# Prologue rework: the first quarter's input norm taken from transposed x, early staging of the first two weights, and the per-layer embedding of quarter 1 moved into the tail loop

A Trainium2 kernel in Tile, reviewed for correctness before it was run.

## The reference

~~~python
import jax, jax.numpy as jnp
from jax import lax
import numpy as np
D_MODEL = 1024
BATCH = 1
SEQ = 2048
DEPTH = 1
PLE_DIM = 256
MIX_WIDTH = D_MODEL
GDN_WIDTH = MIX_WIDTH // 2
HGRN_WIDTH = MIX_WIDTH - GDN_WIDTH
HEAD_DIM = 128
GDN_HEADS = GDN_WIDTH // HEAD_DIM
HGRN_HEADS = HGRN_WIDTH // HEAD_DIM
CONV_WIDTH = 4
GDN_CHUNK = 64
HGRN_CHUNK = 16
D_FF = 4 * D_MODEL
EPS = 1e-6
OFF_GDN_QKV = 0
OFF_GDN_Z = OFF_GDN_QKV + 3 * GDN_WIDTH
OFF_GDN_A = OFF_GDN_Z + GDN_WIDTH
OFF_GDN_B = OFF_GDN_A + GDN_HEADS
OFF_HG_F = OFF_GDN_B + GDN_HEADS
OFF_HG_I = OFF_HG_F + HGRN_WIDTH
OFF_HG_Q = OFF_HG_I + HGRN_WIDTH
OFF_HG_G = OFF_HG_Q + HGRN_WIDTH
IN_COLS = OFF_HG_G + HGRN_WIDTH
kernel_name = 'hymba_gdn_hgrn2_sandwich_ple'
def rms_norm(x, w):
    xf = x.astype(jnp.float32)
    xf = xf * lax.rsqrt(jnp.mean(xf * xf, axis=-1, keepdims=True) + EPS)
    return (xf * w.astype(jnp.float32)).astype(x.dtype)
def gated_head_norm(o, w, z):
    o = o * lax.rsqrt(jnp.mean(o * o, axis=-1, keepdims=True) + EPS)
    return o * w.astype(jnp.float32) * jax.nn.silu(z)
def l2norm(t):
    return t * lax.rsqrt(jnp.sum(t * t, axis=-1, keepdims=True) + EPS)
def causal_depthwise_conv(x, w):
    k_w = w.shape[0]
    xp = jnp.pad(x, ((0, 0), (k_w - 1, 0), (0, 0)))
    return lax.conv_general_dilated(xp, w[:, None, :], window_strides=(1,), padding='VALID',
                                    dimension_numbers=('NWC', 'WIO', 'NWC'),
                                    feature_group_count=x.shape[-1])
def gated_delta_rule_chunked(q, k, v, g, beta):
    bsz, t_len, nh, dk = q.shape
    dv = v.shape[-1]
    c = GDN_CHUNK
    n = t_len // c
    q = q * (dk ** -0.5)
    q, k, v = (t.transpose(0, 2, 1, 3).reshape(bsz, nh, n, c, t.shape[-1]) for t in (q, k, v))
    g, beta = (t.transpose(0, 2, 1).reshape(bsz, nh, n, c) for t in (g, beta))
    gc = jnp.cumsum(g, axis=-1)
    causal = jnp.tril(jnp.ones((c, c), bool))
    strict = jnp.tril(jnp.ones((c, c), bool), -1)
    decay = jnp.exp(jnp.where(causal, gc[..., :, None] - gc[..., None, :], -jnp.inf))
    k_beta = k * beta[..., None]
    v_beta = v * beta[..., None]
    lmat = jnp.einsum('bhncd,bhnsd->bhncs', k_beta, k) * decay
    a_mat = jnp.eye(c, dtype=jnp.float32) + jnp.where(strict, lmat, 0.0)
    solve = lambda rhs: lax.linalg.triangular_solve(a_mat, rhs, left_side=True, lower=True,
                                                    unit_diagonal=True)
    u = solve(v_beta)
    w = solve(k_beta * jnp.exp(gc)[..., None])
    qk = jnp.einsum('bhncd,bhnsd->bhncs', q, k) * decay
    qg = q * jnp.exp(gc)[..., None]
    k_tail = k * jnp.exp(gc[..., -1:] - gc)[..., None]
    chunk_decay = jnp.exp(gc[..., -1])
    xs = tuple(jnp.moveaxis(t, 2, 0) for t in (u, w, qk, qg, k_tail, chunk_decay))
    def step(s, inp):
        u_n, w_n, qk_n, qg_n, kt_n, cd_n = inp
        v_new = u_n - jnp.einsum('bhcd,bhde->bhce', w_n, s)
        o = jnp.einsum('bhcd,bhde->bhce', qg_n, s) + jnp.einsum('bhcs,bhse->bhce', qk_n, v_new)
        s = s * cd_n[..., None, None] + jnp.einsum('bhcd,bhce->bhde', kt_n, v_new)
        return s, o
    s0 = jnp.zeros((bsz, nh, dk, dv), jnp.float32)
    _, o = lax.scan(step, s0, xs)
    return o.transpose(1, 0, 3, 2, 4).reshape(bsz, t_len, nh, dv)
def hgrn2_chunked(q, k, v, log_f):
    bsz, t_len, nh, dk = q.shape
    dv = v.shape[-1]
    c = HGRN_CHUNK
    n = t_len // c
    to_chunks = lambda t: jnp.moveaxis(t.reshape(bsz, n, c, nh, t.shape[-1]), 1, 0)
    bc = jnp.cumsum(to_chunks(log_f), axis=2)
    causal = jnp.tril(jnp.ones((c, c), bool))[None, :, :, None, None]
    def step(s, inp):
        q_n, k_n, v_n, b_n = inp
        pair = jnp.exp(jnp.where(causal, b_n[:, :, None] - b_n[:, None, :], -jnp.inf))
        att = jnp.einsum('bihd,bjhd,bijhd->bhij', q_n, k_n, pair)
        o = jnp.einsum('bhij,bjhe->bihe', att, v_n) + jnp.einsum('bihd,bhde->bihe', q_n * jnp.exp(b_n), s)
        b_last = b_n[:, -1]
        s = s * jnp.exp(b_last)[..., None] + jnp.einsum('bjhd,bjhe->bhde',
                                                         k_n * jnp.exp(b_last[:, None] - b_n), v_n)
        return s, o
    s0 = jnp.zeros((bsz, nh, dk, dv), jnp.float32)
    _, o = lax.scan(step, s0, (to_chunks(q), to_chunks(k), to_chunks(v), bc))
    return jnp.moveaxis(o, 0, 1).reshape(bsz, t_len, nh, dv)
def setup_inputs(seed: int = 0) -> dict:
    key = jax.random.key(seed)
    ks = jax.random.split(key, 20)
    f32 = jnp.float32
    nrm = lambda k, shape, scale: scale * jax.random.normal(k, shape, f32)
    gain = lambda k, shape: 1.0 + 0.02 * jax.random.normal(k, shape, f32)
    return {
        'x': jax.random.normal(ks[0], (BATCH, SEQ, D_MODEL), f32),
        'p': jax.random.normal(ks[1], (DEPTH, BATCH, SEQ, PLE_DIM), f32),
        'pre_mix_norm': gain(ks[2], (DEPTH, D_MODEL)),
        'w_in': nrm(ks[3], (DEPTH, D_MODEL, IN_COLS), D_MODEL ** -0.5),
        'gdn_conv': nrm(ks[4], (DEPTH, CONV_WIDTH, 3 * GDN_WIDTH), CONV_WIDTH ** -0.5),
        'gdn_a_log': jnp.log(jax.random.uniform(ks[5], (DEPTH, GDN_HEADS), f32, 1.0, 16.0)),
        'gdn_dt_bias': nrm(ks[6], (DEPTH, GDN_HEADS), 0.1),
        'gdn_norm': gain(ks[7], (DEPTH, HEAD_DIM)),
        'hgrn_lb_logits': nrm(ks[8], (DEPTH, HGRN_WIDTH), 1.0),
        'hgrn_norm': gain(ks[9], (DEPTH, HEAD_DIM)),
        'w_out': nrm(ks[10], (DEPTH, MIX_WIDTH, D_MODEL), MIX_WIDTH ** -0.5),
        'post_mix_norm': gain(ks[11], (DEPTH, D_MODEL)),
        'pre_mlp_norm': gain(ks[12], (DEPTH, D_MODEL)),
        'w_mlp_up': nrm(ks[13], (DEPTH, D_MODEL, D_FF), D_MODEL ** -0.5),
        'w_mlp_down': nrm(ks[14], (DEPTH, D_FF, D_MODEL), D_FF ** -0.5),
        'post_mlp_norm': gain(ks[15], (DEPTH, D_MODEL)),
        'w_ple_proj': nrm(ks[16], (DEPTH, PLE_DIM, D_MODEL), PLE_DIM ** -0.5),
        'ple_norm': gain(ks[17], (DEPTH, D_MODEL)),
        'w_ple_gate': nrm(ks[18], (DEPTH, D_MODEL, D_MODEL), D_MODEL ** -0.5),
    }
def reference(x, p, pre_mix_norm, w_in, gdn_conv, gdn_a_log, gdn_dt_bias, gdn_norm,
              hgrn_lb_logits, hgrn_norm, w_out, post_mix_norm, pre_mlp_norm, w_mlp_up,
              w_mlp_down, post_mlp_norm, w_ple_proj, ple_norm, w_ple_gate):
    f32 = jnp.float32
    bsz, t_len, _ = x.shape
    lb_cum = jnp.cumsum(jax.nn.softmax(hgrn_lb_logits.astype(f32), axis=0), axis=0)
    lower_bounds = lb_cum - lb_cum[0:1]
    h = x
    for i in range(DEPTH):
        hn = rms_norm(h, pre_mix_norm[i])
        proj = jnp.einsum('btd,dc->btc', hn, w_in[i]).astype(f32)
        qkv = proj[..., OFF_GDN_QKV:OFF_GDN_Z]
        z_gdn = proj[..., OFF_GDN_Z:OFF_GDN_A].reshape(bsz, t_len, GDN_HEADS, HEAD_DIM)
        a_gdn = proj[..., OFF_GDN_A:OFF_GDN_B]
        b_gdn = proj[..., OFF_GDN_B:OFF_HG_F]
        f_pre = proj[..., OFF_HG_F:OFF_HG_I].reshape(bsz, t_len, HGRN_HEADS, HEAD_DIM)
        i_hg = proj[..., OFF_HG_I:OFF_HG_Q].reshape(bsz, t_len, HGRN_HEADS, HEAD_DIM)
        q_hg = proj[..., OFF_HG_Q:OFF_HG_G].reshape(bsz, t_len, HGRN_HEADS, HEAD_DIM)
        g_hg = proj[..., OFF_HG_G:IN_COLS].reshape(bsz, t_len, HGRN_HEADS, HEAD_DIM)
        qkv = jax.nn.silu(causal_depthwise_conv(qkv, gdn_conv[i].astype(f32)))
        q_a, k_a, v_a = jnp.split(qkv, 3, axis=-1)
        q_a = l2norm(q_a.reshape(bsz, t_len, GDN_HEADS, HEAD_DIM))
        k_a = l2norm(k_a.reshape(bsz, t_len, GDN_HEADS, HEAD_DIM))
        v_a = v_a.reshape(bsz, t_len, GDN_HEADS, HEAD_DIM)
        beta = jax.nn.sigmoid(b_gdn)
        g_dec = -jnp.exp(gdn_a_log[i].astype(f32)) * jax.nn.softplus(a_gdn + gdn_dt_bias[i].astype(f32))
        o_a = gated_delta_rule_chunked(q_a, k_a, v_a, g_dec, beta)
        o_a = gated_head_norm(o_a, gdn_norm[i], z_gdn)
        lb = lower_bounds[i].reshape(HGRN_HEADS, HEAD_DIM)
        log_f = jnp.logaddexp(jax.nn.log_sigmoid(f_pre), jnp.log(lb) + jax.nn.log_sigmoid(-f_pre))
        k_b = (1.0 - lb) * jax.nn.sigmoid(-f_pre)
        o_b = hgrn2_chunked(jax.nn.silu(q_hg), k_b, i_hg, log_f)
        o_b = gated_head_norm(o_b, hgrn_norm[i], g_hg)
        mix = jnp.concatenate([o_a.reshape(bsz, t_len, GDN_WIDTH),
                               o_b.reshape(bsz, t_len, HGRN_WIDTH)], axis=-1).astype(h.dtype)
        mix_out = jnp.einsum('btc,cd->btd', mix, w_out[i])
        h = h + rms_norm(mix_out, post_mix_norm[i])
        u = jnp.einsum('btd,df->btf', rms_norm(h, pre_mlp_norm[i]), w_mlp_up[i])
        y = jnp.einsum('btf,fd->btd', jnp.square(jax.nn.relu(u)), w_mlp_down[i])
        h = h + rms_norm(y, post_mlp_norm[i])
        e = rms_norm(jnp.einsum('bte,ed->btd', p[i], w_ple_proj[i]), ple_norm[i])
        gate = jax.nn.sigmoid(jnp.einsum('btd,de->bte', h, w_ple_gate[i]))
        h = h + e * gate
    return h
_drawn_inputs = setup_inputs
def setup_inputs(seed=0):
    import zlib
    import numpy as np
    out = dict(_drawn_inputs(seed))
    spreads = {}
    factors = {'gdn_a_log': 4.188,
     'gdn_dt_bias': 8.0,
     'gdn_norm': 21.2,
     'hgrn_norm': 15.867,
     'post_mix_norm': 10.544,
     'pre_mlp_norm': 14.339,
     'post_mlp_norm': 18.501,
     'ple_norm': 36.394}
    for name, (base, spread) in spreads.items():
        noise = np.random.default_rng([zlib.crc32(name.encode()), seed]).standard_normal(out[name].shape)
        drawn = base * np.exp(spread * noise) if base else spread * noise
        out[name] = __import__('jax').numpy.asarray(drawn.astype(out[name].dtype))
    for name, factor in factors.items():
        out[name] = (out[name] * factor).astype(out[name].dtype)
    return out
~~~

## The kernel before

This version passed the check below.

Parts that the change does not touch are left out, as marked.

~~~python
from contextlib import ExitStack
from functools import partial
import numpy as np
import concourse.bass as bass
import concourse.tile as tile
from concourse import mybir
from concourse._compat import with_exitstack
F32 = mybir.dt.float32
F32R = mybir.dt.float32r
BF16 = mybir.dt.bfloat16
U32 = mybir.dt.uint32
AF = mybir.ActivationFunctionType
ALU = mybir.AluOpType
AX = mybir.AxisListType
PSUM = bass.MemoryType.PSUM
DRAM = bass.MemoryType.DRAM
P = 128
T = 2048
D = 1024
KD = D // P
QT = 512
NQ = T // QT
NC = QT // P
FF = 4096
PLE = 256
EPS = 1e-6
LEVELS = (1, 2, 4, 8, 16, 32, 64)
SB = 32
NB = P // SB
GR = P // (NC * NB)
GC = SB // GR
R_PREMIX, R_POSTMIX, R_PREMLP, R_POSTMLP, R_PLE = 0, 8, 16, 24, 32
R_GNORM, R_HNORM, R_LB, R_CONV = 40, 41, 42, 46
N_ROWS = R_CONV + 48
C_IDENT, C_NEG, C_UNIT, C_MASK = 0, 1, 2, 3
N_CONST = C_MASK + 2 * len(LEVELS)
OUT_STEPS = (1, 5) + tuple(range(7, 15)) + (15, 25)
MLP_STEPS = (1, 5) + tuple(range(7, 25, 2))
A_STEPS = ((3, 6, 7, 9, 10, 12, 14, 16, 17, 18, 19, 20, 21, 22, 24, 26, 28, 30, 32, 34, 36)
           + tuple(range(38, 50)) + (50, 52, 54, 55, 57, 59))
I_STEPS = (22,)
B_STEPS = (24, 27, 30, 32, 34, 36, 38, 40, 42, 43, 44, 45, 46, 48, 50, 51, 53, 55)
A_LAST = A_STEPS[:14] + (24, 25, 27, 28, 29, 30, 31) + tuple(range(32, 44)) + (44, 46, 48, 49, 51, 53)
B_LAST = (24, 26, 27, 28, 29, 30, 31, 32, 33, 34, 35, 36, 37, 39, 41, 42, 44, 46)
LAST = 44
# ... lines 46 to 58 left out
def trunk(ctx, tc, x, xT, pT, vecs, w_in, w_ab, gdn_a_log, gdn_dt_bias, w_out, w_up, w_down,
          w_ple, w_gate, consts, out):
    nc = tc.nc
    V, S, G, PE = nc.vector, nc.scalar, nc.gpsimd, nc.tensor
    cp = ctx.enter_context(tc.tile_pool(name="cp", bufs=1))
    ra = ctx.enter_context(tc.tile_pool(name="ra", bufs=10))
    wctx = ctx.enter_context(ExitStack())
    wp = wctx.enter_context(tc.tile_pool(name="wp", bufs=3, side="right"))
    st = ctx.enter_context(tc.tile_pool(name="st", bufs=2))
    sm = ctx.enter_context(tc.tile_pool(name="sm", bufs=3))
    dr = ctx.enter_context(tc.tile_pool(name="dr", bufs=1, space=DRAM))
    pm = ctx.enter_context(tc.tile_pool(name="pm", bufs=2, space=PSUM))
    pp = ctx.enter_context(tc.tile_pool(name="pp", bufs=4, space=PSUM))
    ph = pp
    po = ctx.enter_context(tc.tile_pool(name="po", bufs=2, space=PSUM))
    def bank(name, pool=None):
        return (pool or pm).tile([P, QT], F32, tag="ps", name=name)
    def blk(c):
        return slice(c * P, (c + 1) * P)
    mixers = ctx.enter_context(ExitStack())
    cm = mixers.enter_context(tc.tile_pool(name="cm", bufs=1))
    cst = cm.tile([P, N_CONST, P], F32, name="cst")
    rows = cp.tile([N_ROWS, P], F32, name="rows")
    dec = cp.tile([4, 2], F32, name="dec")
# ... lines 83 to 88 left out
    cols = cp.tile([P, N_ROWS], F32, name="cols")
    gate_w = cp.tile([P, 2], F32, name="gate_w")
    ple_w = cp.tile([P, KD], F32, name="ple_w")
    def col(r):
        return cols[:, r : r + 1]
    lg = cols[:, R_LB : R_LB + 4]
    lb = cp.tile([P, 4], F32, name="lb")
    lb1 = cp.tile([P, 4], F32, name="lb1")
    ha = cp.tile([P, 4], F32, name="ha")
    hna = cp.tile([P, 4], F32, name="hna")
    hb = cp.tile([P, 4], F32, name="hb")
    nexpa = cp.tile([4, 1], F32, name="nexpa")
# ... lines 101 to 116 left out
    mhalf = cp.tile([P, NC], F32, name="mhalf")
    V.memset(mhalf, -0.5)
    one = cm.tile([P, P], F32, name="one")
    ones = cp.tile([P, P], F32R, name="ones")
    V.memset(one, 1.0)
    V.tensor_copy(ones, one)
    def rsqrt(v):
        G.tensor_tensor(v, v, mhalf, ALU.pow)
    def split(t, eng, raw):
        S.activation(t[:, 0], raw, AF.Copy)
        eng.tensor_tensor(t[:, 1], raw, t[:, 0], ALU.subtract)
    def weights(name, src, k=KD):
        w = wp.tile([P, 2, k, P], F32R, tag="whl", name=f"w_{name}")
        raw = wp.tile([P, k, P], F32, tag="raw", name=f"raw_{name}", bufs=2)
# ... lines 131 to 134 left out
    def keep(key, w):
        c = dr.tile([P, 2 * KD * P], F32, name=f"cache_{key}")
        nc.sync.dma_start(c, w.bitcast(F32).rearrange("p h k n -> p (h k n)"))
        cached[key] = c
    def reload(key, name):
        w = wp.tile([P, 2, KD, P], F32R, tag="whl", name=f"w_{name}")
# ... lines 141 to 151 left out
    def operand(pool, src, name, scale=None, rsb=None, raw=None, stage=None):
        if raw is None:
            raw = stage.tile([P, QT], F32, tag="ld", name=f"raw_{name}", bufs=2)
            nc.sync.dma_start(raw, src)
        if scale is not None:
            V.scalar_tensor_tensor(raw, raw, scale, rsb, ALU.mult, ALU.mult)
        t = pool.tile([P, 2, QT], F32R, tag="ring", name=name)
        split(t, V, raw)
        return t
    def plain(t):
# ... lines 162 to 165 left out
    def squares(acc, src, k, name, eng=V):
        if acc is None:
            acc = st.tile([P, QT], F32, tag="acc", name=f"acc_{name}", bufs=3)
            S.activation(acc, src, AF.Square)
        else:
            sq = st.tile([P, QT], F32, tag="sq", name=f"sq_{name}_{k}", bufs=1)
            S.activation(sq, src, AF.Square)
            eng.tensor_tensor(acc, acc, sq, ALU.add)
        return acc
    def spread(m, name):
        rd = dr.tile([1, QT], F32, name=f"rd_{name}")
        nc.sync.dma_start(rd.rearrange("o (p n) -> (o p) n", n=NC), m)
        return rd
    def spread_load(rd, name, pool=None, tag="rsb", bufs=2):
        rsb = (pool or st).tile([P, QT], F32, tag=tag, name=f"rsb_{name}", bufs=bufs)
        nc.sync.dma_start(rsb, rd.broadcast_to([P, QT]))
        return rsb
    def row_norm(acc, scale, eps, name):
        out = []
        for _ in norm_steps(acc, scale, eps, name, out.append):
            pass
        return out[0]
    def tok(q):
        return slice(q * QT, (q + 1) * QT)
    mixd = [[dr.tile([P, QT], F32, name=f"mixd{q}_{k}") for k in range(KD)] for q in range(NQ)]
    h1d = [[dr.tile([P, QT], F32, name=f"h1d{q}_{k}") for k in range(KD)] for q in range(NQ)]
    h2d = [[dr.tile([P, QT], F32, name=f"h2d{q}_{k}") for k in range(KD)] for q in range(NQ)]
    ed = [[dr.tile([P, QT], F32, name=f"ed{q}_{k}") for k in range(KD)] for q in range(NQ)]
    ple_r = [None] * NQ
    def norm_steps(acc, scale, eps, name, done, pool=None):
        hl = st.tile([P, 2, QT], F32R, tag="hl", name=f"hl_{name}", bufs=1)
        split(hl, V, acc)
        yield
        ps = bank(f"nrm_{name}", pool or pp)
        PE.matmul(ps, ones, hl[:, 0, :], start=True, stop=False)
        PE.matmul(ps, ones, hl[:, 1, :], start=False, stop=True)
        row = acc[0:1, :]
        S.activation(row, ps[0:1, :], AF.Copy)
        sd = dr.tile([1, QT], F32, name=f"sd_{name}")
        nc.sync.dma_start(sd, row)
        yield
        m = sm.tile([P, NC], F32, tag="m", name=f"m_{name}")
        nc.sync.dma_start(m, sd.rearrange("o (p n) -> (o p) n", n=NC))
        V.tensor_scalar(m, m, scale, eps, ALU.mult, ALU.add)
        rsqrt(m)
        yield
        rd = dr.tile([1, QT], F32, name=f"rd_{name}")
        nc.sync.dma_start(rd.rearrange("o (p n) -> (o p) n", n=NC), m)
        done(rd)
    def stage_ple(i, name):
        raw = wp.tile([P, KD, P], F32, tag="raw", name=f"raw_{name}", bufs=2)
        nc.sync.dma_start(raw.rearrange("p (d k) n -> p d k n", k=2),
                          w_ple[4 * i : 4 * i + 4].rearrange("d p k n -> p d k n"))
        def ready(eng):
            w = wp.tile([P, 2, KD, P], F32R, tag="whl", name=f"w_{name}")
            for half in range(2):
                sl = slice(half * KD // 2, (half + 1) * KD // 2)
                split(w[:, :, sl], eng, raw[:, sl])
            return w
        return ready
    def embed_tile(q, d, w, pt, accs, pool, bufs):
        ps = bank(f"mme_{q}_{d}")
        project(ps, w[:, :, 2 * (d % 4) : 2 * (d % 4) + 2], pt)
        e = pool.tile([P, QT], F32, tag="ld", name=f"e{q}_{d}", bufs=bufs)
        S.activation(e, ps, AF.Copy)
        accs[q] = squares(accs[q], ps, d, f"e{q}")
        return lambda: nc.sync.dma_start(ed[q][d], e)
    ctx.enter_context(tc.manual_schedule(engines={mybir.EngineType.PE}))
    x_r, xts, accs = {}, {0: []}, {0: None, 1: None}
    turn, second = [0], []
    def next_pool():
        turn[0] += 1
        return ra if (turn[0] - 1) % 28 < 10 else second[0]
    xin = {}
    def mix_operands(q):
        xin[q] = []
        for k in range(KD):
            t = next_pool().tile([P, 2, QT], F32R, tag="ring", name=f"mixT{q}_{k}")
            nc.sync.dma_start(plain(t), mixd[q][k])
            split_in_place(t)
            xin[q].append(t)
            yield
    clock, agenda = [0], {}
    def tick():
        for gen in agenda.pop(clock[0], ()):
            next(gen, None)
        clock[0] += 1
    with ExitStack() as ectx:
        es = ectx.enter_context(tc.tile_pool(name="es", bufs=1))
        with tc.manual_schedule(engines={mybir.EngineType.SP}):
            ple0 = stage_ple(0, "plea0")
            praw = [es.tile([P, 2, QT], F32, name=f"praw{q}") for q in range(2)]
            nc.sync.dma_start(praw[0], pT[:, tok(0)].rearrange("(k p) t -> p k t", p=P))
            rows4 = x[tok(0), :].rearrange("(p c) d -> p c d", c=NC)
            xs = es.tile([P, NC, D], F32, name="xs")
            for c in range(0, NC, 2):
                nc.sync.dma_start(xs[:, c : c + 2], rows4[:, c : c + 2])
            nc.sync.dma_start(ident, consts[:, C_IDENT])
            nc.sync.dma_start(rows, vecs)
            nc.sync.dma_start(dec[:, 0:1], gdn_a_log.rearrange("o h -> h o"))
            nc.sync.dma_start(dec[:, 1:2], gdn_dt_bias.rearrange("o h -> h o"))
            nc.sync.dma_start(praw[1], pT[:, tok(1)].rearrange("(k p) t -> p k t", p=P))
            ple1 = stage_ple(1, "plea1")
            xraw = es.tile([P, KD, QT], F32, name="xraw")
            for k in range(0, KD, 2):
                nc.sync.dma_start(xraw[:, k : k + 2],
                                  xT[k * P : (k + 2) * P, tok(0)].rearrange("(k p) t -> p k t", p=P))
            nc.sync.dma_start(cst[:, C_NEG:], consts[:, C_NEG:])
            ple = [ple0(V), None]
            pts = [[operand(ra, None, f"pT{q}_{k}", raw=praw[q][:, k]) for k in range(2)] for q in range(1)]
            ss = sm.tile([P, NC], F32, tag="ss", name="ss_x0")
            for c in range(NC):
                S.activation(xs[:, c], xs[:, c], AF.Square, accum_out=ss[:, c : c + 1])
            V.tensor_scalar(ss, ss, 1.0 / D, EPS, ALU.mult, ALU.add)
            rsqrt(ss)
            stores = []
            for d in range(4):
                stores.append(embed_tile(0, d, ple[0], pts[0], accs, es, 6))
                if d == 1:
                    vectors()
            pts.append([operand(ra, None, f"pT1_{k}", raw=praw[1][:, k]) for k in range(2)])
            ple[1] = ple1(V)
            x_r[0] = spread(ss, "x0")
            rsb = spread_load(x_r[0], "x0")
            for d, q in [(d, 1) for d in range(4)] + [(d, q) for d in range(4, KD) for q in range(2)]:
                stores.append(embed_tile(q, d, ple[d // 4], pts[q], accs, es, 6))
                stores.pop(0)()
                if len(xts[0]) < KD:
                    k = len(xts[0])
                    xts[0].append(operand(ra, None, f"xt0_{k}", col(R_PREMIX + k), rsb, raw=xraw[:, k]))
            for f in stores:
                f()
    with mixers as mctx:
        mp = mctx.enter_context(tc.tile_pool(name="mp", bufs=1))
        m2 = mctx.enter_context(tc.tile_pool(name="m2", bufs=2))
        def flat(t):
            return t.rearrange("p a b -> p (a b)")
        def mt(name, tag, bufs=1, shape=(P, NC, P)):
            return mp.tile(list(shape), F32, tag=tag, name=name, bufs=bufs)
        hist = mp.tile([P, 12, 3], F32, name="hist")
        bound = mp.tile([P, 12, 3], F32, name="bound")
        V.memset(bound, 0.0)
        um = {lev: mp.tile([P, NC, P], F32, name=f"um{lev}") for lev in (5, 6)}
# ... lines 309 to 311 left out
        for h in range(8):
            s0 = mp.tile([P, P], F32, tag=f"S{h}", name=f"S{h}_0", bufs=2)
            V.memset(s0, 0.0)
            state[h] = s0
        def x_scale(q):
            ss2 = sm.tile([P, 2, NC], F32, tag="ss2", name=f"ss2_x{q}")
            rows4 = x[tok(q), :].rearrange("(p c) d -> p c d", c=NC)
            for c in range(NC):
                for a in range(2):
                    t = m2.tile([P, QT], F32, tag="ld", name=f"xs{q}_{c}_{a}", bufs=2)
                    nc.sync.dma_start(t, rows4[:, c, a * QT : (a + 1) * QT])
                    S.activation(t, t, AF.Square, accum_out=ss2[:, a, c : c + 1])
                    yield
            ss = sm.tile([P, NC], F32, tag="ss", name=f"ss_x{q}")
            V.tensor_tensor(ss, ss2[:, 0, :], ss2[:, 1, :], ALU.add)
            V.tensor_scalar(ss, ss, 1.0 / D, EPS, ALU.mult, ALU.add)
            rsqrt(ss)
            yield
            x_r[q] = spread(ss, f"x{q}")
        def stage(name, src, k=KD):
            raw = wp.tile([P, k, P], F32, tag="raw", name=f"raw_{name}", bufs=2)
            nc.sync.dma_start(raw, src)
            def ready():
                w = wp.tile([P, 2, k, P], F32R, tag="whl", name=f"w_{name}")
                split(w, G, raw)
                return w
            return ready
        def decays(ps, q):
            gb = mt(f"gb_{q}", "gb", 1, (36, QT))
            sp = m2.tile([4, QT], F32, tag="tmp", name=f"sp_{q}")
            se = m2.tile([4, QT], F32, tag="th", name=f"se_{q}")
            S.activation(sp, ps[0:4, :], AF.Identity, bias=dec[:, 1:2])
            V.memset(gb, 0.0)
            S.activation(gb[32:36, :], ps[32:36, :], AF.Tanh, scale=0.5)
            V.tensor_scalar(gb[32:36, :], gb[32:36, :], 0.5, 0.5, ALU.mult, ALU.add)
            V.scalar_tensor_tensor(se, sp, -1.0, sp, ALU.mult, ALU.max)
            S.activation(se, se, AF.Exp, scale=-1.0)
            S.activation(se, se, AF.Ln, bias=1.0)
            V.scalar_tensor_tensor(sp, sp, 0.0, se, ALU.max, ALU.add)
            V.tensor_scalar(sp, sp, nexpa, None, ALU.mult)
            for c in range(NC):
                V.tensor_tensor_scan(gb[0:4, blk(c)], one[0:4, :], sp[:, blk(c)], 0.0, ALU.mult, ALU.add)
            gd = dr.tile([4, QT], F32, name=f"gd{q}")
            decay[q] = [gd, None]
            yield
            nc.sync.dma_start(gd, gb[0:4, :])
            yield
            ps = bank(f"ps_gb_{q}", ph)
            for c in range(NC):
                PE.transpose(ps[:, c * 36 : (c + 1) * 36], gb[:, blk(c)], ident[:36, :36])
            gcol = sm.tile([P, NC, 36], F32, tag="gcol", name=f"gcol_{q}", bufs=2)
            V.tensor_copy(gcol.rearrange("p c n -> p (c n)"), ps[:, : NC * 36])
            decay[q][1] = gcol
        def silu2(dst, src, name):
            th = m2.tile([P, QT], F32, tag="th", name=f"th_{name}")
            S.activation(th, src, AF.Tanh, scale=0.5)
            V.scalar_tensor_tensor(dst, th, 1.0, src, ALU.add, ALU.mult)
        def boundary():
            w = cols[:, R_CONV : R_CONV + 36].rearrange("p (t j) -> p t j", t=3)
            V.tensor_tensor(bound, hist, w[:, 0, :, None].broadcast_to([P, 12, 3]), ALU.mult)
            for tap, n in ((1, 2), (2, 1)):
                t = sm.tile([P, 12, n], F32, tag="bt", name=f"bt{tap}", bufs=1)
                V.tensor_tensor(t, hist[:, :, tap:], w[:, tap, :, None].broadcast_to([P, 12, n]), ALU.mult)
                V.tensor_tensor(bound[:, :, :n], bound[:, :, :n], t, ALU.add)
        def conv_silu(ps, j, name, tag, bufs):
            acc = m2.tile([P, QT], F32, tag="tmp", name=f"acc_{name}")
            S.activation(acc, ps, AF.Copy, scale=col(R_CONV + 36 + j))
            for tap in range(3):
                w, d = col(R_CONV + tap * 12 + j), 3 - tap
                V.scalar_tensor_tensor(acc[:, d:], ps[:, : QT - d], w, acc[:, d:], ALU.mult, ALU.add)
            V.tensor_tensor(acc[:, :3], acc[:, :3], bound[:, j, :], ALU.add)
            S.activation(hist[:, j, :], ps[:, QT - 3 :], AF.Copy)
            y = m2.tile([P, QT], F32, tag=tag, name=f"y_{name}", bufs=bufs)
            silu2(y, acc, name)
            return y
        def turned(src, name, pool=None):
            ps = bank(f"t_{name}", pool)
            for c in range(NC):
                PE.transpose(ps[:, blk(c)], src[:, blk(c)], ident)
            return ps
        def gate(ps, n, name):
            th = m2.tile([P, QT], F32, tag="th", name=f"th_{name}")
            zt = m2.tile([P, QT], F32, tag="zt", name=f"zt_{name}", bufs=4)
            S.activation(th, ps, AF.Tanh, scale=0.5)
            S.activation(zt, ps, AF.Copy, scale=gate_w[:, n : n + 1])
            V.scalar_tensor_tensor(zt, th, 1.0, zt, ALU.add, ALU.mult)
            return zt
        def finish(q, h, pso, zt, extra, eps, n):
            og = st.tile([P, QT], F32, tag="late", name=f"og_{n}")
            sq = st.tile([P, QT], F32, tag="acc", name=f"osq_{n}", bufs=3)
# ... lines 402 to 412 left out
        def gdn_mixer(q, h, live):
# ... lines 414 to 420 left out
            cd = sm.tile([P, NC], F32, tag="cd", name=f"cd_{n}")
            tail = sm.tile([P, NC], F32, tag="tail", name=f"tail_{n}")
# ... lines 423 to 433 left out
            ssk = sm.tile([P, NC], F32, tag="ssk", name=f"ssk_{n}")
            rk = sm.tile([P, NC], F32, tag="rk", name=f"rk_{n}")
            cc = sm.tile([P, NC], F32, tag="cc", name=f"cc_{n}")
            ncc = sm.tile([P, NC], F32, tag="ncc", name=f"ncc_{n}")
            inv = sm.tile([P, NC], F32, tag="inv", name=f"inv_{n}")
            psk = turned(kT, f"k{n}", pp)
            ktail = mt(f"kt_{n}", "ktail", 2)
            for c in range(NC):
                junk = m2.tile([P, P], BF16, tag="jk", name=f"jk_{n}_{c}")
# ... lines 443 to 454 left out
            q2 = m2.tile([P, QT], F32, tag="q2", name=f"q2_{n}")
# ... lines 456 to 475 left out
            ud = dr.tile([NC, NB, SB, SB], F32, name=f"ud_{n}")
# ... lines 477 to 492 left out
            xd = dr.tile([NC, NB, SB, SB], F32, name=f"xd_{n}")
# ... lines 494 to 503 left out
            for lev in (5, 6):
# ... lines 505 to 511 left out
                pt = m2.tile([P, NC, P], F32, tag="pt", name=f"pt_{n}_{lev}", bufs=1)
# ... lines 513 to 531 left out
            for c in range(NC):
# ... lines 533 to 535 left out
                r = m2.tile([P, P], F32, tag="r", name=f"r_{n}_{c}", bufs=1)
# ... lines 537 to 540 left out
                w = m2.tile([P, P], F32, tag="w", name=f"w_{n}_{c}")
# ... lines 542 to 545 left out
                s2 = mp.tile([P, P], F32, tag=f"S{h}", name=f"S_{n}_{c}", bufs=2)
# ... lines 547 to 552 left out
        def hgrn_mixer(q, h, live):
# ... lines 554 to 609 left out
            for c in range(NC):
# ... lines 611 to 613 left out
                s2 = mp.tile([P, P], F32, tag=f"S{4 + h}", name=f"S_{n}_{c}", bufs=2)
# ... lines 615 to 628 left out
        def to_f(ps, q, h, g, b):
            n = f"h{q}_{h}"
            th = m2.tile([P, QT], F32, tag="th", name=f"th_{n}")
            S.activation(th, ps, AF.Tanh, scale=0.5)
            f = m2.tile([P, QT], F32, tag="f", name=f"f_{n}", bufs=1)
            k = m2.tile([P, QT], F32, tag="k", name=f"k_{n}")
# ... lines 635 to 637 left out
        def to_i(ps, q, h, g, b):
            iT = m2.tile([P, QT], F32, tag="tmp", name=f"iT_h{q}_{h}")
            S.activation(iT, ps, AF.Copy)
            b["i"] = iT
        def turn_i(q, h, b):
            n = f"h{q}_{h}"
            v = m2.tile([P, NC, P], F32, tag="v", name=f"v_{n}", bufs=2)
# ... lines 645 to 647 left out
        def to_hq(ps, q, h, g, b):
            qq = m2.tile([P, QT], F32, tag="q", name=f"q_h{q}_{h}")
# ... lines 650 to 653 left out
        KINDS = ((4, to_k), (0, to_q), (8, to_v), (12, to_z), (16, to_f), (20, to_i), (24, to_hq), (28, to_hg))
        decay = {}
        works = []
        def at(t, gen, offsets):
            for o in offsets:
                agenda.setdefault(t + o, []).append(gen)
# ... lines 660 to 664 left out
        STEPS = SPT = 3
# ... lines 666 to 677 left out
        staged, split_w = {}, {}
        def stage_work(j):
            if j < len(works) and works[j][3] == 0:
                staged[j] = stage(works[j][0], works[j][2])
        def split_work(j):
            if j < len(works):
                split_w[j] = staged.pop(j)() if j in staged else reload(works[j][1], works[j][0])
        def keep_work(j):
            if works[j][3] == 0:
                keep(works[j][1], split_w[j])
        def load_x(q):
            rsb = spread_load(x_r[q], f"x{q}", m2, "rsx", 1)
            raws = {}
            def load(k):
                raws[k] = m2.tile([P, QT], F32, tag="ld", name=f"raw_xt{q}_{k}", bufs=2)
                nc.sync.dma_start(raws[k], xT[blk(k), tok(q)])
            def scale(k):
                V.scalar_tensor_tensor(raws[k], raws[k], col(R_PREMIX + k), rsb, ALU.mult, ALU.mult)
            def ready(k):
                t = ra.tile([P, 2, QT], F32R, tag="ring", name=f"xt{q}_{k}")
                split(t, V, raws.pop(k))
                xts[q].append(t)
            xts[q] = []
            for k in (0, 1):
                load(k)
            yield
            for k in (2, 4):
                t = wp.tile([P, 2, QT], F32, tag="raw", name=f"raw_xt{q}_{k}", bufs=2)
                nc.sync.dma_start(t, xT[k * P : (k + 2) * P, tok(q)].rearrange("(k p) t -> p k t", p=P))
                raws[k], raws[k + 1] = t[:, 0], t[:, 1]
            for k in (0, 1):
                scale(k)
                ready(k)
                load(k + 6)
                yield
            for k in range(2, KD):
                scale(k)
                if k % 2:
                    yield
            for k in range(2, KD):
                ready(k)
                if k % 2:
                    yield
        def down_sums(g):
            a = [wp.tile([P, 2, QT], F32, tag="raw", name=f"wd{g}_{i}", bufs=2) for i in range(2)]
            for i in range(2):
                nc.sync.dma_start(a[i].rearrange("p c n -> p (c n)"), w_down[blk(g + i * FF // P // 2), :])
            yield
            (a11, a21), (a12, a22) = ((t[:, 0], t[:, 1]) for t in a)
# ... lines 727 to 732 left out
            for i, names in enumerate((("2", "3"), ("4", "1"))):
                c = dr.tile([P, 2 * QT], F32, name=f"sumd{g}_{i}")
                nc.sync.dma_start(c, a[i].rearrange("p c n -> p (c n)"))
                for k, n in enumerate(names):
                    sumd[n, g] = c, k
        per_q = SPT * (1 + 8 * 4)
        starts = [per_q * q + 5 + n * i for q, m, n in ((1, 6, 14), (2, 5, 16), (3, 5, 16)) for i in range(m)]
        for g, t in enumerate(starts):
            at(t, down_sums(g), (0, 4, 6, 10))
        for q in range(1, NQ):
            at(per_q * (q - 1) + 30, x_scale(q), range(0, 20, 2))
            at(per_q * q, load_x(q), range(-9, 0))
            call(per_q * q, boundary)
        for q in range(2):
            at(0, norm_steps(accs[q], 1.0 / D, EPS, f"e{q}", partial(ple_r.__setitem__, q)),
               [4 * q + i for i in (0, 2, 4, 5)])
        with tc.manual_schedule(engines={mybir.EngineType.SP}):
            stage_work(0)
            stage_work(1)
            split_work(0)
            stage_work(2)
            split_work(1)
            for j, (name, key, src, q, h, then, g, b) in enumerate(works):
                split_work(j + 2)
                stage_work(j + 3)
                keep_work(j)
                ps = bank(f"mm_{name}")
                w, xt = split_w.pop(j), xts[q]
                terms = []
                for k, xk in enumerate(xt):
                    terms += [(w[:, 0, k, :], xk[:, 0, :]), (w[:, 0, k, :], xk[:, 1, :]), (w[:, 1, k, :], xk[:, 0, :])]
                nt = len(terms)
                for s in range(SPT):
                    for i in range(s * nt // SPT, (s + 1) * nt // SPT):
                        PE.matmul(ps, *terms[i], start=i == 0, stop=i == nt - 1)
                    if s == SPT - 1:
                        if h is None:
                            at(clock[0], decays(ps, q), (0, 2, 4, 5))
                        else:
                            then(ps, q, h, g, b)
                    tick()
            qs = (2, 3)
            ple = [stage_ple(i, f"pleb{i}") for i in range(2)]
            pts = {q: [operand(ra, pT[blk(k), tok(q)], f"pT{q}_{k}", stage=m2) for k in range(2)] for q in qs}
            ple = [w(G) for w in ple]
            fill = [(q, d) for d in range(KD) for q in qs]
            accs, store = {q: None for q in qs}, None
            at(clock[0], mix_operands(0), range(5, 21, 2))
            while clock[0] <= last:
                if fill:
                    q, d = fill.pop(0)
                    new = embed_tile(q, d, ple[d // 4], pts[q], accs, m2, 2)
                    if store:
                        store()
                    store = new
                    if d == KD - 1:
                        at(clock[0], norm_steps(accs[q], 1.0 / D, EPS, f"e{q}", partial(ple_r.__setitem__, q)),
                           [1 + 3 * (q - 2) + i for i in (0, 2, 4, 5)])
                elif store:
                    store()
                    store = None
                tick()
    second.append(ctx.enter_context(tc.tile_pool(name="rb", bufs=18, reuse_waits="tile")))
    f2 = ctx.enter_context(tc.tile_pool(name="f2", bufs=1, reuse_waits="tile"))
    octx = ctx.enter_context(ExitStack())
    tp = octx.enter_context(tc.tile_pool(name="tp", bufs=2, reuse_waits="tile"))
    beat = [0]
    def later(gen, offsets):
        for o in offsets:
            agenda.setdefault(clock[0] + o, []).append(gen)
    def mm(ps, a, b, start, stop):
        if beat[0] % 8 == 0:
            tick()
        beat[0] += 1
        PE.matmul(ps, a, b, start=start, stop=stop)
    def product(ps, w, xt, start=True, stop=True):
        terms = []
        for wk, xk in zip(w, xt):
            terms += [(wk[0], xk[:, 0, :]), (wk[0], xk[:, 1, :]), (wk[1], xk[:, 0, :])]
        n = len(terms)
        for i, (a, b) in enumerate(terms):
            mm(ps, a, b, start and i == 0, stop and i == n - 1)
    def columns(*tiles):
        return [(t[:, 0, k, :], t[:, 1, k, :]) for t in tiles for k in range(t.shape[2])]
    def ytile(name):
        return f2.tile([P, QT], F32, tag="y", name=name, bufs=16)
    def late(src, name):
        t = st.tile([P, QT], F32, tag="late", name=name)
        nc.sync.dma_start(t, src)
        return t
    h1_r = [None] * NQ
    def rstd_steps(acc, scale, eps, name, done, pool=None, home=None, wait=False):
        hl = st.tile([P, 2, QT], F32R, tag="hl", name=f"hl_{name}", bufs=1)
        split(hl, V, acc)
        yield
        ps = bank(f"nrm_{name}", pool or pp)
        PE.matmul(ps, ones, hl[:, 0, :], start=True, stop=False)
        PE.matmul(ps, ones, hl[:, 1, :], start=False, stop=True)
        r = home() if home else st.tile([P, QT], F32, tag="rsb", name=f"r_{name}", bufs=2)
        t = st.tile([P, QT], F32, tag="sq", name=f"rr_{name}", bufs=1)
        V.tensor_scalar(acc, ps, scale, eps, ALU.mult, ALU.add)
        S.activation(r, acc, AF.Ln)
        S.activation(r, r, AF.Exp, scale=-0.5)
        S.activation(t, r, AF.Square)
        V.tensor_tensor(t, t, acc, ALU.mult)
        V.tensor_scalar(t, t, -0.5, 1.5, ALU.mult, ALU.add)
        V.tensor_tensor(r, r, t, ALU.mult)
        if wait:
            yield
        done(r)
    def row_of(rows, q):
        def store(r):
            rows[q] = dr.tile([1, QT], F32, name=f"row{len(kept_rows)}")
            kept_rows.append(rows[q])
            nc.sync.dma_start(rows[q], r[0:1, :])
        return store
    kept_rows = []
    def residual(q, y_of, rsb, skip, gain, dst, name, sums=None):
        xk = late(skip(0), f"x{name}{q}_0")
        y = y_of(0)
        total, put = None, None
        for d in range(KD):
            yield
            if put:
                nc.sync.dma_start(*put)
            if d + 1 < KD:
                nxt, ynxt = late(skip(d + 1), f"x{name}{q}_{d + 1}"), y_of(d + 1)
            V.scalar_tensor_tensor(y, y, col(gain + d), rsb, ALU.mult, ALU.mult)
            V.tensor_tensor(y, y, xk, ALU.add)
            put = dst[d], y
            if sums is not None:
                total = squares(total, y, d, f"{sums}{q}")
            xk, y = nxt, ynxt
        yield
        nc.sync.dma_start(*put)
        return total
    def normed(q, ys, acc, skip, gain, dst, name, sums=None, pool=None):
        rd = []
        yield from rstd_steps(acc, 1.0 / D, EPS, f"{name}{q}", rd.append, pool)
        total = yield from residual(q, lambda d: ys[d], rd[0], skip, gain, dst, name, sums)
        if sums is not None:
            yield from rstd_steps(total, 1.0 / D, EPS, f"{sums}{q}", partial(h1_r.__setitem__, q), pool,
                                  lambda: tp.tile([P, QT], F32, tag="rsn", name=f"rn{q}"))
    o_r = {}
    def passed(q):
        rsb = spread_load(o_r[q], f"po{q}")
        def y_of(d):
            y = ytile(f"yp{q}_{d}")
            nc.sync.dma_start(y, yod[q][d])
            return y
        total = yield from residual(q, y_of, rsb, lambda d: xT[blk(d), tok(q)], R_POSTMIX, h1d[q], "p", "h")
        yield from rstd_steps(total, 1.0 / D, EPS, f"h{q}", row_of(h1_r, q), po, wait=True)
    yod = {q: [dr.tile([P, QT], F32, name=f"yod{q}_{d}") for d in range(KD)] for q in (2, 3)}
    def run(gen):
        for _ in gen:
            pass
    tops = {}
    def moving(half, n, k, raw):
        x = next_pool().tile([P, 2, QT], F32R, tag="ring", name=f"t{n}_{half}_{k}")
        split(x, V, raw)
        tops[half][n].append(x)
    def start_operands(half):
        tops[half] = {n: [] for n in ("11", "3", "1", "2", "21", "4", "22")}
    first_b = {}
    def early_operands():
        start_operands(0)
        for k in range(KD // 2):
            for n, kk in (("11", k), ("21", k + KD // 2)):
                b = first_b[kk] = ytile(f"be_{kk}")
                nc.sync.dma_start(b, h1d[0][kk])
                V.scalar_tensor_tensor(b, b, col(R_PREMLP + kk), h1_r[0], ALU.mult, ALU.mult)
                moving(0, n, k, b)
                yield
    def up_operands(half, rsb):
        qs = (2 * half, 2 * half + 1)
        early = half in tops
# ... lines 909 to 947 left out
    def stage_out(j):
        if j < len(order) and order[j][0] < RAW:
            raw = wp.tile([P, KD, P], F32, tag="raw", name=f"raw_out{j}", bufs=2)
            nc.sync.dma_start(raw, w_out[order[j][1]])
            staged[j] = raw
    def ready_out(j):
# ... lines 954 to 958 left out
        ready[j] = wp.tile([P, 2, KD, P], F32R, tag="whl", name=f"w_out{j}")
# ... lines 960 to 962 left out
    RAW = 3
# ... lines 964 to 969 left out
    for j, (q, d) in enumerate(order):
# ... lines 971 to 987 left out
        y = ytile(f"yo{q}_{d}") if q < 2 else tp.tile([P, QT], F32, tag="stg", name=f"yo{q}_{d}")
# ... lines 989 to 995 left out
        elif d == KD - 1:
            later(rstd_steps(acc, 1.0 / D, EPS, f"o{q}", row_of(o_r, q), po, wait=True), OUT_STEPS[:2] + (9,))
    run(prep)
    octx.close()
    wctx.close()
    ctx.enter_context(tc.manual_schedule(engines={mybir.EngineType.SP}))
    bp = ctx.enter_context(tc.tile_pool(name="bp", bufs=10, side="right", reuse_waits="tile"))
    def block(name):
        return bp.tile([P, 2, KD // 2, P], F32R, tag="blk", name=name)
    NG = FF // P // 2
# ... lines 1006 to 1036 left out
    STRASSEN_DOWN = True
    hidd = {}
    def keep_hidden(half, g, n, t):
        hidd[half, n, g] = dr.tile([P, QT], F32, name=f"hid{n}_{half}_{g}")
# ... lines 1041 to 1058 left out
    stored = []
    def up(half, g, x, between, together=False):
        n = f"{half}_{g}"
        t = tops[half]
# ... lines 1063 to 1110 left out
    if STRASSEN_DOWN:
        DOWN = (("11", "11"), ("12", "21"), ("2", "2"), ("3", "3"), ("22", "4"), ("1", "1"), ("4", "22"))
    else:
        DOWN = (("11", "11"), ("12", "21"), ("21", "11"), ("22", "21"), ("11", "12"), ("12", "22"), ("21", "12"),
                ("22", "22"))
    ND = len(DOWN) * NG
    LOOK = 3
    ring = {}
    def down_pair(half, j):
# ... lines 1120 to 1123 left out
        a = bp.tile([P, 2, QT], F32R, tag="blk", name=f"da_{half}_{j}")
# ... lines 1125 to 1131 left out
        b = bp.tile([P, 2, QT], F32R, tag="blk", name=f"db_{half}_{j}")
# ... lines 1133 to 1140 left out
    def down(half, between):
# ... lines 1142 to 1144 left out
        def close(s, tiles):
            for d, t in enumerate(tiles):
                acc[s] = squares(acc[s], t, f"{len(y)}_{d}", f"y{qs[s]}", G)
        def end(s, pool):
            ys = y["11"] + y["21"] if s == 0 else y["12"] + y["22"]
            later(normed(qs[s], ys, acc[s], lambda d, q=qs[s]: h1d[q][d], R_POSTMLP, h2d[qs[s]], "y", pool=pool),
# ... lines 1151 to 1207 left out
    def gate_operands(q):
        xin[q] = []
        for k in range(KD):
            t = next_pool().tile([P, 2, QT], F32R, tag="ring", name=f"h2T{q}_{k}")
# ... lines 1212 to 1269 left out
    def embedded(q, d, rsb):
        t = bp.tile([P, 2, QT], F32, tag="blk", name=f"eg{q}_{d}")
# ... lines 1272 to 1311 left out
def kernel(x, p, pre_mix_norm, w_in, gdn_conv, gdn_a_log, gdn_dt_bias, gdn_norm, hgrn_lb_logits,
# ... lines 1313 to 1333 left out
    for name, v in given:
        v = np.ascontiguousarray(v)
        arrays[f"in_{name}_dram"] = v
        args.append(nc.dram_tensor(f"in_{name}_dram", v.shape, mybir.dt.from_np(v.dtype),
                                   kind="ExternalInput").ap())
    args.append(nc.dram_tensor("out_0_dram", (D, T), F32, kind="ExternalOutput").ap())
# ... lines 1340 to 1344 left out
~~~

## The change

The start-up phase is shortened. The RMS scale of quarter 0 is now computed from the transposed tiles in `xraw` by squares, an all-ones matmul and `rstd_steps`, so the row-layout load of `x` and the DRAM round trip through `spread` are not needed. Only quarter 0's embedding tiles stay in the prologue, and the first two mixer weights are prefetched there through `first_w`. The embedding tiles of quarters 1, 2 and 3 now fill the PE while the last mixer heads drain, with each quarter's `pT` operands loaded just before they are needed.

~~~diff
--- before.py
+++ after.py
@@ -211,8 +211,27 @@
         yield
         rd = dr.tile([1, QT], F32, name=f"rd_{name}")
         nc.sync.dma_start(rd.rearrange("o (p n) -> (o p) n", n=NC), m)
         done(rd)
+    def rstd_steps(acc, scale, eps, name, done, pool=None, home=None, wait=False):
+        hl = st.tile([P, 2, QT], F32R, tag="hl", name=f"hl_{name}", bufs=1)
+        split(hl, V, acc)
+        yield
+        ps = bank(f"nrm_{name}", pool or pp)
+        PE.matmul(ps, ones, hl[:, 0, :], start=True, stop=False)
+        PE.matmul(ps, ones, hl[:, 1, :], start=False, stop=True)
+        r = home() if home else st.tile([P, QT], F32, tag="rsb", name=f"r_{name}", bufs=2)
+        t = st.tile([P, QT], F32, tag="sq", name=f"rr_{name}", bufs=1)
+        V.tensor_scalar(acc, ps, scale, eps, ALU.mult, ALU.add)
+        S.activation(r, acc, AF.Ln)
+        S.activation(r, r, AF.Exp, scale=-0.5)
+        S.activation(t, r, AF.Square)
+        V.tensor_tensor(t, t, acc, ALU.mult)
+        V.tensor_scalar(t, t, -0.5, 1.5, ALU.mult, ALU.add)
+        V.tensor_tensor(r, r, t, ALU.mult)
+        if wait:
+            yield
+        done(r)
     def stage_ple(i, name):
         raw = wp.tile([P, KD, P], F32, tag="raw", name=f"raw_{name}", bufs=2)
         nc.sync.dma_start(raw.rearrange("p (d k) n -> p d k n", k=2),
                           w_ple[4 * i : 4 * i + 4].rearrange("d p k n -> p d k n"))
@@ -222,17 +241,25 @@
                 sl = slice(half * KD // 2, (half + 1) * KD // 2)
                 split(w[:, :, sl], eng, raw[:, sl])
             return w
         return ready
+    def stage(name, src, k=KD):
+        raw = wp.tile([P, k, P], F32, tag="raw", name=f"raw_{name}", bufs=2)
+        nc.sync.dma_start(raw, src)
+        def ready():
+            w = wp.tile([P, 2, k, P], F32R, tag="whl", name=f"w_{name}")
+            split(w, G, raw)
+            return w
+        return ready
     def embed_tile(q, d, w, pt, accs, pool, bufs):
         ps = bank(f"mme_{q}_{d}")
         project(ps, w[:, :, 2 * (d % 4) : 2 * (d % 4) + 2], pt)
         e = pool.tile([P, QT], F32, tag="ld", name=f"e{q}_{d}", bufs=bufs)
         S.activation(e, ps, AF.Copy)
         accs[q] = squares(accs[q], ps, d, f"e{q}")
         return lambda: nc.sync.dma_start(ed[q][d], e)
     ctx.enter_context(tc.manual_schedule(engines={mybir.EngineType.PE}))
-    x_r, xts, accs = {}, {0: []}, {0: None, 1: None}
+    x_r, xts, accs = {}, {0: []}, {0: None}
     turn, second = [0], []
     def next_pool():
         turn[0] += 1
         return ra if (turn[0] - 1) % 28 < 10 else second[0]
@@ -253,47 +280,45 @@
     with ExitStack() as ectx:
         es = ectx.enter_context(tc.tile_pool(name="es", bufs=1))
         with tc.manual_schedule(engines={mybir.EngineType.SP}):
             ple0 = stage_ple(0, "plea0")
-            praw = [es.tile([P, 2, QT], F32, name=f"praw{q}") for q in range(2)]
-            nc.sync.dma_start(praw[0], pT[:, tok(0)].rearrange("(k p) t -> p k t", p=P))
-            rows4 = x[tok(0), :].rearrange("(p c) d -> p c d", c=NC)
-            xs = es.tile([P, NC, D], F32, name="xs")
-            for c in range(0, NC, 2):
-                nc.sync.dma_start(xs[:, c : c + 2], rows4[:, c : c + 2])
+            praw = es.tile([P, 2, QT], F32, name="praw0")
+            nc.sync.dma_start(praw, pT[:, tok(0)].rearrange("(k p) t -> p k t", p=P))
+            xraw = es.tile([P, KD, QT], F32, name="xraw")
+            for k in range(0, KD, 2):
+                nc.sync.dma_start(xraw[:, k : k + 2],
+                                  xT[k * P : (k + 2) * P, tok(0)].rearrange("(k p) t -> p k t", p=P))
             nc.sync.dma_start(ident, consts[:, C_IDENT])
             nc.sync.dma_start(rows, vecs)
             nc.sync.dma_start(dec[:, 0:1], gdn_a_log.rearrange("o h -> h o"))
             nc.sync.dma_start(dec[:, 1:2], gdn_dt_bias.rearrange("o h -> h o"))
-            nc.sync.dma_start(praw[1], pT[:, tok(1)].rearrange("(k p) t -> p k t", p=P))
             ple1 = stage_ple(1, "plea1")
-            xraw = es.tile([P, KD, QT], F32, name="xraw")
+            ple = [ple0(V), None]
+            pt = [operand(ra, None, f"pT0_{k}", raw=praw[:, k]) for k in range(2)]
+            total = es.tile([P, 2, QT], F32, name="xtotal")
             for k in range(0, KD, 2):
-                nc.sync.dma_start(xraw[:, k : k + 2],
-                                  xT[k * P : (k + 2) * P, tok(0)].rearrange("(k p) t -> p k t", p=P))
-            nc.sync.dma_start(cst[:, C_NEG:], consts[:, C_NEG:])
-            ple = [ple0(V), None]
-            pts = [[operand(ra, None, f"pT{q}_{k}", raw=praw[q][:, k]) for k in range(2)] for q in range(1)]
-            ss = sm.tile([P, NC], F32, tag="ss", name="ss_x0")
-            for c in range(NC):
-                S.activation(xs[:, c], xs[:, c], AF.Square, accum_out=ss[:, c : c + 1])
-            V.tensor_scalar(ss, ss, 1.0 / D, EPS, ALU.mult, ALU.add)
-            rsqrt(ss)
-            stores = []
+                if k == 0:
+                    S.activation(total, xraw[:, :2], AF.Square)
+                else:
+                    sq = es.tile([P, 2, QT], F32, tag="xsq", name=f"xsq{k}", bufs=2)
+                    S.activation(sq, xraw[:, k : k + 2], AF.Square)
+                    V.tensor_tensor(total, total, sq, ALU.add)
+            acc = st.tile([P, QT], F32, tag="acc", name="acc_x0", bufs=3)
+            V.tensor_tensor(acc, total[:, 0], total[:, 1], ALU.add)
+            stores, rsb = [], []
             for d in range(4):
-                stores.append(embed_tile(0, d, ple[0], pts[0], accs, es, 6))
+                stores.append(embed_tile(0, d, ple[0], pt, accs, es, 8))
                 if d == 1:
                     vectors()
-            pts.append([operand(ra, None, f"pT1_{k}", raw=praw[1][:, k]) for k in range(2)])
             ple[1] = ple1(V)
-            x_r[0] = spread(ss, "x0")
-            rsb = spread_load(x_r[0], "x0")
-            for d, q in [(d, 1) for d in range(4)] + [(d, q) for d in range(4, KD) for q in range(2)]:
-                stores.append(embed_tile(q, d, ple[d // 4], pts[q], accs, es, 6))
-                stores.pop(0)()
-                if len(xts[0]) < KD:
-                    k = len(xts[0])
-                    xts[0].append(operand(ra, None, f"xt0_{k}", col(R_PREMIX + k), rsb, raw=xraw[:, k]))
+            for _ in rstd_steps(acc, 1.0 / D, EPS, "x0", rsb.append):
+                pass
+            first_w = [stage("ab0", w_ab), stage("4_0_0", w_in[4])]
+            nc.sync.dma_start(cst[:, C_NEG:], consts[:, C_NEG:])
+            for d in range(4, KD):
+                stores.append(embed_tile(0, d, ple[1], pt, accs, es, 8))
+            for k in range(KD):
+                xts[0].append(operand(ra, None, f"xt0_{k}", col(R_PREMIX + k), rsb[0], raw=xraw[:, k]))
             for f in stores:
                 f()
     with mixers as mctx:
         mp = mctx.enter_context(tc.tile_pool(name="mp", bufs=1))
@@ -327,16 +352,8 @@
             V.tensor_scalar(ss, ss, 1.0 / D, EPS, ALU.mult, ALU.add)
             rsqrt(ss)
             yield
             x_r[q] = spread(ss, f"x{q}")
-        def stage(name, src, k=KD):
-            raw = wp.tile([P, k, P], F32, tag="raw", name=f"raw_{name}", bufs=2)
-            nc.sync.dma_start(raw, src)
-            def ready():
-                w = wp.tile([P, 2, k, P], F32R, tag="whl", name=f"w_{name}")
-                split(w, G, raw)
-                return w
-            return ready
         def decays(ps, q):
             gb = mt(f"gb_{q}", "gb", 1, (36, QT))
             sp = m2.tile([4, QT], F32, tag="tmp", name=f"sp_{q}")
             se = m2.tile([4, QT], F32, tag="th", name=f"se_{q}")
@@ -742,14 +759,11 @@
         for q in range(1, NQ):
             at(per_q * (q - 1) + 30, x_scale(q), range(0, 20, 2))
             at(per_q * q, load_x(q), range(-9, 0))
             call(per_q * q, boundary)
-        for q in range(2):
-            at(0, norm_steps(accs[q], 1.0 / D, EPS, f"e{q}", partial(ple_r.__setitem__, q)),
-               [4 * q + i for i in (0, 2, 4, 5)])
+        at(0, norm_steps(accs[0], 1.0 / D, EPS, "e0", partial(ple_r.__setitem__, 0)), (2, 4, 6, 7))
         with tc.manual_schedule(engines={mybir.EngineType.SP}):
-            stage_work(0)
-            stage_work(1)
+            staged.update(enumerate(first_w))
             split_work(0)
             stage_work(2)
             split_work(1)
             for j, (name, key, src, q, h, then, g, b) in enumerate(works):
@@ -770,25 +784,31 @@
                             at(clock[0], decays(ps, q), (0, 2, 4, 5))
                         else:
                             then(ps, q, h, g, b)
                     tick()
-            qs = (2, 3)
+            qs = (1, 2, 3)
             ple = [stage_ple(i, f"pleb{i}") for i in range(2)]
-            pts = {q: [operand(ra, pT[blk(k), tok(q)], f"pT{q}_{k}", stage=m2) for k in range(2)] for q in qs}
+            def load_p(q):
+                return [operand(ra, pT[blk(k), tok(q)], f"pT{q}_{k}", stage=m2) for k in range(2)]
+            pts = {1: load_p(1)}
             ple = [w(G) for w in ple]
-            fill = [(q, d) for d in range(KD) for q in qs]
+            fill = [(q, d) for q in qs for d in range(KD)]
             accs, store = {q: None for q in qs}, None
             at(clock[0], mix_operands(0), range(5, 21, 2))
-            while clock[0] <= last:
+            while clock[0] <= last or fill:
                 if fill:
                     q, d = fill.pop(0)
                     new = embed_tile(q, d, ple[d // 4], pts[q], accs, m2, 2)
                     if store:
                         store()
                     store = new
+                    if d == KD - 2 and q + 1 in qs:
+                        store()
+                        store = None
+                        pts[q + 1] = load_p(q + 1)
                     if d == KD - 1:
                         at(clock[0], norm_steps(accs[q], 1.0 / D, EPS, f"e{q}", partial(ple_r.__setitem__, q)),
-                           [1 + 3 * (q - 2) + i for i in (0, 2, 4, 5)])
+                           [1 + i for i in (0, 2, 4, 5)])
                 elif store:
                     store()
                     store = None
                 tick()
@@ -820,27 +840,8 @@
         t = st.tile([P, QT], F32, tag="late", name=name)
         nc.sync.dma_start(t, src)
         return t
     h1_r = [None] * NQ
-    def rstd_steps(acc, scale, eps, name, done, pool=None, home=None, wait=False):
-        hl = st.tile([P, 2, QT], F32R, tag="hl", name=f"hl_{name}", bufs=1)
-        split(hl, V, acc)
-        yield
-        ps = bank(f"nrm_{name}", pool or pp)
-        PE.matmul(ps, ones, hl[:, 0, :], start=True, stop=False)
-        PE.matmul(ps, ones, hl[:, 1, :], start=False, stop=True)
-        r = home() if home else st.tile([P, QT], F32, tag="rsb", name=f"r_{name}", bufs=2)
-        t = st.tile([P, QT], F32, tag="sq", name=f"rr_{name}", bufs=1)
-        V.tensor_scalar(acc, ps, scale, eps, ALU.mult, ALU.add)
-        S.activation(r, acc, AF.Ln)
-        S.activation(r, r, AF.Exp, scale=-0.5)
-        S.activation(t, r, AF.Square)
-        V.tensor_tensor(t, t, acc, ALU.mult)
-        V.tensor_scalar(t, t, -0.5, 1.5, ALU.mult, ALU.add)
-        V.tensor_tensor(r, r, t, ALU.mult)
-        if wait:
-            yield
-        done(r)
     def row_of(rows, q):
         def store(r):
             rows[q] = dr.tile([1, QT], F32, name=f"row{len(kept_rows)}")
             kept_rows.append(rows[q])
~~~

## The check

The check is the build for the chip, then a run in the instruction-level simulator with its race detector on. The run must end, and the outputs must be finite and agree with the reference within bounds. The ways it can end:

A. it passes
B. a data race: two accesses to the same memory (SBUF, PSUM or DRAM) that nothing orders, a PSUM bank conflict among them
C. a semaphore race: a wait that different increments can meet, or an increment or clear that is not ordered with a wait and can change what the wait sees
D. deadlock or hang: instructions wait on each other for ever, whether the build finds the cycle, the simulator stops, or the run times out
E. NaN or inf turns up in an output or on the way
F. wrong values: finite, but they differ from the reference by more than the check allows
G. a read of memory that was never written or still holds another tile's data, or an access out of bounds
H. the build refuses the kernel: no space, an operand or instruction that the hardware rules do not allow, or a check of the builder such as low-precision accumulation
I. the chip stops the program with an error

## The review, before the run

**Tail loop and its pending store (least trusted).** `embed_tile` returns a closure, and the DMA into `ed[q][d]` happens only when that closure is called. Each iteration calls the previous tile's `store()`. The last tile depends on the branch `elif store: store()`, which needs one more iteration after `fill` is empty.

- `fill` grew from 16 to 24 entries. Let C be the clock when the works end: 4 × 33 works × 3 ticks = 396.
- The last entry, (3, 7), is popped at C+23. The clock then becomes C+24, and the loop continues only if `clock[0] <= last or fill`. `fill` is empty, so this needs `last >= C+24`.
- `last` is set in lines not shown, but the constants point to its value. The last head's eight works begin at C−24. `A_STEPS` begins at 3, just after its k work, and `B_STEPS` at 24, just after its eighth work. `LAST = 44` is the step in `A_LAST` after the scan range 32..43. That gives `last` = C+20, and `mix_operands(0)`, which ends at C+19, fits it.
- Counting from the end of the k work instead gives C+22, still too small. The new `or fill` itself suggests that `fill` outlasts `last`.

On that reading the loop exits with `store` still holding the closure for e3_7. The code goes straight on to `second.append(...)`, and nothing flushes it. The old loop finished `fill` at C+15 and had spare iterations. `ed[3][7]` then has no writer, while the gate phase needs it through `embedded(q, d, rsb)`. That is a read of a DRAM tile never written, either reported as such or seen as NaN. The condition would need `or store`, or a flush after the loop.

**`ld` slots in m2 (2) with SP in program order.** At d == 6 both e(q,5) and e(q,6) are stored before `load_p(q + 1)` takes their slots. e(q,7) waits only for the split of the first raw tile. No cycle.

**`ring` slots in ra (10).** The prologue uses 2 + 8. In the tail, mix0_5 at C+15 meets five mix tiles, pT2 and pT3: nine live, one free. mix0_7 meets seven plus pT3. Safe.

**`hl` (1 slot).** Every `norm_steps` window here runs two ticks from split to matmul, so PE order matches slot order. `rstd_steps` for x0 runs straight through. Safe.

**`acc` (3) and `sq` (1).** At most e2, one head's osq and e3 overlap near C+16. `rr_x0` frees `sq` before embed 0_4 needs it. Safe.

**`raw` (2) and `whl` (3).** ab0 and 4_0_0 wait only for the `ple0` and `ple1` splits, both emitted earlier. `staged.update(enumerate(first_w))` replaces `stage_work(0)` and `stage_work(1)`. w_ab and w_in[4] agree with the first `KINDS` entry (4, to_k).

**es space.** praw 4 + xraw 16 + total 4 + xsq 8 + ld 16 = 48 KiB, against 52 KiB before. Eight `ld` slots hold all eight e tiles until the final stores.

**Constants.** The `cst[:, C_NEG:]` load now follows `vectors()`. That is safe if `vectors` reads only ident, rows and dec, as the separate ident load suggests.

**PSUM.** The x0 norm takes a pp bank with start on its first matmul and stop on its second. Embeds hold a pm bank only until ScalarE has read it. The new norm ticks near the scan are a small deadlock risk.

**Numerics.** Squares are summed over all eight k, and the ones matmul broadcasts the sum to every partition. The result matches the column layout of `xraw`. Ln, Exp and one Newton step are already used elsewhere. The squares read `xraw` before the in-place scaling, and Tile orders the two.

Chances: A 15, B 2, C 1, D 6, E 23, F 3, G 42, H 7, I 1.

Forecast: G.

## The result

The version produced NaN or inf.

~~~text
NonfiniteError: ed3_7_229 has 65536 nan elements, 100%
~~~

## The repair

A later version passed the same check. Against the failing version:

~~~diff
--- before.py
+++ after.py
@@ -806,18 +806,20 @@
                         store = None
                         pts[q + 1] = load_p(q + 1)
                     if d == KD - 1:
                         at(clock[0], norm_steps(accs[q], 1.0 / D, EPS, f"e{q}", partial(ple_r.__setitem__, q)),
                            [1 + i for i in (0, 2, 4, 5)])
                 elif store:
                     store()
                     store = None
                 tick()
+            if store:
+                store()
     second.append(ctx.enter_context(tc.tile_pool(name="rb", bufs=18, reuse_waits="tile")))
     f2 = ctx.enter_context(tc.tile_pool(name="f2", bufs=1, reuse_waits="tile"))
     octx = ctx.enter_context(ExitStack())
     tp = octx.enter_context(tc.tile_pool(name="tp", bufs=2, reuse_waits="tile"))
     beat = [0]
     def later(gen, offsets):
         for o in offsets:
             agenda.setdefault(clock[0] + o, []).append(gen)
     def mm(ps, a, b, start, stop):
~~~

## Why

The fault is in the exit of the tail loop. `embed_tile` does not store its result. It returns `lambda: nc.sync.dma_start(ed[q][d], e)`, and the loop keeps that closure in `store` and, except for the tiles it flushes at once before `load_p`, calls it one iteration later. Each iteration that pops from `fill` flushes the previous tile if that is still pending. The last tile has no successor, so its flush depends on one further iteration that finds `fill` empty and takes `elif store:`.

Let C be the clock when the works end. There are `per_q = SPT * (1 + 8 * 4)` = 99 ticks in a quarter, so C is 396 after four quarters.

- Before the change, `fill` held 16 entries, popped at C to C+15. The flush came at C+16, under `while clock[0] <= last`.
- After it, `fill = [(q, d) for q in qs for d in range(KD)]` with `qs = (1, 2, 3)` holds 24 entries, popped at C to C+23. The last of them is (3, 7).
- After that pop, `tick()` makes the clock C+24 and the condition is `clock[0] <= last or fill`. `fill` is empty, so only `last >= C+24` gives the flush its iteration.

The line that sets `last` is left out, but the runs bound it. The old version passed, and its own last store needed `last >= C+16`. The new version lost its last store, which needs `last <= C+23`. The clause `or fill` keeps the loop alive until every tile is computed, but not until every tile is stored.

The loop therefore ends with `store` holding the closure for (3, 7). No DMA into `ed[3][7]` is ever emitted. The simulator fills memory that was never written with NaN. The report fits exactly: `ed3_7_229 has 65536 nan elements, 100%`. A [P, QT] tile has 128 × 512 = 65536 elements, and all of them are NaN. Wrong arithmetic in the embedding would have had to spoil every element of this one tile, and the repair touches no arithmetic.

The repair adds `if store:` and `store()` after the loop. This emits the missing DMA. Its indentation keeps it inside the `with` that holds `m2`, the pool of the source tile `e3_7`, so the source is still allocated. It also stays inside the manual SP schedule, after the earlier stores. If the loop does reach its `elif`, `store` is None and nothing is stored twice. This is a cure: the tile gets its writer and no check is relaxed. The repair changes no other line, so the new norm of quarter 0, the early `first_w` loads, the `load_p` order and the late e3 norm steps all pass as they stand.

The evidence does not settle the exact value of `last` within C+16 to C+23. It also does not show whether the tool raised the error at a DMA that read the tile or in a scan of tensors.

## On a chip

It would do harm on a chip: by the code, no DMA is ever issued for this tile, so whatever bytes lay in that DRAM buffer would enter the embedding term for features 896 to 1023 of tokens 1536 to 2047, with wrong output and nothing in the code shown to raise an error. This rests on the code alone (the lines that read `ed` are left out); no chip run is shown.

## The review in hindsight

The review named the cause but chose another letter. The deciding step was right: it counted 24 entries, put the last pop at C+23 and concluded "this needs `last >= C+24`", then observed that "nothing flushes it". It predicted `ed[3][7]` without a writer, and that is the tile in the report.

The sentence "That is a read of a DRAM tile never written, either reported as such or seen as NaN" also covers what happened. The wrong step was the weighing after it, G at 42 against E at 23. The review left open how the simulator shows such memory. Never-written memory there is filled with NaN, so the missing store into a whole DRAM tile showed up here as nonfinite values. Nothing in the argument pointed to bytes that still belong to an earlier tile.

The value C+20 for `last` came from reading constants whose use is left out. A firmer bound needed no guess. The old loop passed with its flush at C+16, so `last >= C+16` was certain and nothing guaranteed the eight extra ticks that the longer `fill` required.

## What to carry to other kernels

When a loop stores each result one iteration late, check that the last pending store is emitted on every way out, and do it again whenever the trip count or the exit condition changes. A condition that waits for the work list to empty does not wait for the deferred action of the last item; flush after the loop, while the source's pool is still open. A tile that the simulator reports as NaN in every element suggests a missing writer, so count the stores into it before looking at the arithmetic.
